# A change to a kernel

A Trainium2 kernel in Tile. Each change is traced through the code before it is run; then its result is given, and at the end why.

## The inputs

From the reference program:

~~~python
D_MODEL = 1024
BATCH = 1
SEQ = 1024
DEPTH = 1
CHUNK = 64
CONV_WIDTH = D_MODEL
CONV_GROUPS = 16
CONV_K = 3
LRU_WIDTH = D_MODEL
LRU_HEADS = 16
LRU_HEAD_DIM = LRU_WIDTH // LRU_HEADS
LRU_CONV_K = 4
LRU_C = 8.0
D_FF = ((-(-8 * D_MODEL // 3)) + 255) // 256 * 256
RMS_EPS = 1e-6
IN_WIDTHS = (CONV_WIDTH, CONV_WIDTH, CONV_WIDTH, LRU_WIDTH, LRU_WIDTH, D_MODEL, D_MODEL)
IN_TOTAL = sum(IN_WIDTHS)
SPLIT_POINTS = tuple(int(v) for v in np.cumsum(IN_WIDTHS)[:-1])
kernel_name = "hybrid_shortconv_rglru_gated_merge"
_drawn_inputs = setup_inputs
def setup_inputs(seed: int = 0) -> dict:
    key = jax.random.key(seed)
    ks = jax.random.split(key, 24)
    f32 = jnp.float32
    nrm = lambda k, shape, fan_in: jax.random.normal(k, shape, f32) * (fan_in ** -0.5)
    x = jax.random.normal(ks[0], (BATCH, SEQ, D_MODEL), f32)
    ln1_g = 1.0 + 0.02 * jax.random.normal(ks[1], (DEPTH, D_MODEL), f32)
    w_in = nrm(ks[2], (DEPTH, D_MODEL, IN_TOTAL), D_MODEL)
    conv_a_w = nrm(ks[3], (DEPTH, CONV_K, CONV_WIDTH), CONV_K)
    conv_b_w = nrm(ks[4], (DEPTH, LRU_CONV_K, LRU_WIDTH), LRU_CONV_K)
    conv_b_b = 0.02 * jax.random.normal(ks[5], (DEPTH, LRU_WIDTH), f32)
    lru_wa = nrm(ks[6], (DEPTH, LRU_HEADS, LRU_HEAD_DIM, LRU_HEAD_DIM), LRU_HEAD_DIM)
    lru_ba = 0.02 * jax.random.normal(ks[7], (DEPTH, LRU_WIDTH), f32)
    lru_wx = nrm(ks[8], (DEPTH, LRU_HEADS, LRU_HEAD_DIM, LRU_HEAD_DIM), LRU_HEAD_DIM)
    lru_bx = 0.02 * jax.random.normal(ks[9], (DEPTH, LRU_WIDTH), f32)
    u = jax.random.uniform(ks[10], (DEPTH, LRU_WIDTH), f32, 0.9, 0.999)
    s = u ** (1.0 / LRU_C)
    lru_lambda = jnp.log(s) - jnp.log1p(-s)
    w_out_a = nrm(ks[11], (DEPTH, CONV_WIDTH, D_MODEL), CONV_WIDTH)
    w_out_b = nrm(ks[12], (DEPTH, LRU_WIDTH, D_MODEL), LRU_WIDTH)
    gate_bias = 0.02 * jax.random.normal(ks[13], (DEPTH, 2, D_MODEL), f32)
    w_o = nrm(ks[14], (DEPTH, D_MODEL, D_MODEL), D_MODEL)
    ln2_g = 1.0 + 0.02 * jax.random.normal(ks[15], (DEPTH, D_MODEL), f32)
    w_ffn_gate = nrm(ks[16], (DEPTH, D_MODEL, D_FF), D_MODEL)
    w_ffn_up = nrm(ks[17], (DEPTH, D_MODEL, D_FF), D_MODEL)
    w_ffn_down = nrm(ks[18], (DEPTH, D_FF, D_MODEL), D_FF)
    final_g = 1.0 + 0.02 * jax.random.normal(ks[19], (D_MODEL,), f32)
    return {"x": x, "ln1_g": ln1_g, "w_in": w_in, "conv_a_w": conv_a_w,
            "conv_b_w": conv_b_w, "conv_b_b": conv_b_b, "lru_wa": lru_wa,
            "lru_ba": lru_ba, "lru_wx": lru_wx, "lru_bx": lru_bx,
            "lru_lambda": lru_lambda, "w_out_a": w_out_a, "w_out_b": w_out_b,
            "gate_bias": gate_bias, "w_o": w_o, "ln2_g": ln2_g,
            "w_ffn_gate": w_ffn_gate, "w_ffn_up": w_ffn_up,
            "w_ffn_down": w_ffn_down, "final_g": final_g}
def setup_inputs(seed=0):
    import zlib
    import numpy as np
    out = dict(_drawn_inputs(seed))
    spreads = {}
    factors = {'ln1_g': 2.743,
     'lru_ba': 59.662,
     'lru_bx': 54.703,
     'gate_bias': 8.0,
     'ln2_g': 12.072,
     'final_g': 8.047,
     'conv_b_b': 4.791}
    for name, (base, spread) in spreads.items():
        noise = np.random.default_rng([zlib.crc32(name.encode()), seed]).standard_normal(out[name].shape)
        drawn = base * np.exp(spread * noise) if base else spread * noise
        out[name] = __import__('jax').numpy.asarray(drawn.astype(out[name].dtype))
    for name, factor in factors.items():
        out[name] = (out[name] * factor).astype(out[name].dtype)
    return out
~~~

## The kernel

This version passes the check below.

~~~python
from collections import deque
from contextlib import ExitStack
import concourse.bass as bass
import concourse.tile as tile
from concourse import mybir
from concourse._compat import with_exitstack
from concourse.masks import make_identity
F32 = mybir.dt.float32
F32R = mybir.dt.float32r
AF = mybir.ActivationFunctionType
ALU = mybir.AluOpType
P = 128
T = 1024
D = 1024
KT = D // P
HN = 512
H0, H1 = slice(0, HN), slice(HN, T)
NFF = 22
EPS = 1e-6
NF, NW, NRAW, NSUM, NS, NT = 28, 6, 6, 3, 5, 10
LEAD = 5
PRIO = 400
GROUPS = ((0, 3), (3, 3), (6, 3))
LAST = 18
PIECES = ((0, 512), (512, 256), (768, 256))
V_CA, V_CB, V_CBB, V_BA, V_BX, V_LAM = 0, 24, 56, 64, 72, 80
V_GA, V_GB, V_G1, V_G2, V_GF = 88, 96, 104, 112, 120
NV = 128
PRODS = {
    "P1": ("A11", "B11", "a", True),
    "P5": ("S1", "T1", "c", True),
    "P6": ("S2", "T2", "b", False),
    "P2": ("A12", "B21", "a", False),
    "P7": ("S3", "T3", "b", False),
    "P4": ("A22", "T4", "b", False),
    "P3": ("S4", "B22", "c", False),
}
FORMS = ("B11", "T1", "T2", "B21", "T3", "T4", "B22")
@with_exitstack
def trunk(ctx: ExitStack, tc: tile.TileContext, xT, w_first, w_std, w_more, w_in, w_ob, w_oa, w_o, w_gu, wd0, wd1, wd2, w_dl,
          lru, vec, out):
    nc = tc.nc
    cp = ctx.enter_context(tc.tile_pool(name="cp", bufs=1))
    sb = ctx.enter_context(tc.tile_pool(name="sb", bufs=1))
    dr = ctx.enter_context(tc.tile_pool(name="dr", bufs=1, space=bass.MemoryType.DRAM))
    pp = ctx.enter_context(tc.tile_pool(name="pp", bufs=2, space=bass.MemoryType.PSUM))
    cnt = [0]
    def nm(s):
        cnt[0] += 1
        return f"{s}{cnt[0]}"
    def form(s):
        return sb.tile([P, 2, HN], F32R, tag="f", name=nm(s), bufs=NF)
    def wide(s, dt=F32):
        return sb.tile([P, T], dt, tag="f", name=nm(s), bufs=NF)
    def wtile(s):
        return sb.tile([P, 2, HN], F32R, tag="w", name=nm(s), bufs=NW)
    def raw_t(s):
        return sb.tile([P, HN], F32, tag="raw", name=nm(s), bufs=NRAW)
    def sum_t(s, dt=F32):
        return sb.tile([P, HN], dt, tag="sum", name=nm(s), bufs=NSUM)
    pool = {"s": tc.tile_pool(name="lp", bufs=1)}
    pool["now"] = pool["s"].__enter__()
    def second_pool():
        tick(1000)
        pool["s"].__exit__(None, None, None)
        pool["now"] = ctx.enter_context(tc.tile_pool(name="vp", bufs=1))
        pool["late"] = True
    def half(s, dt=F32):
        if "late" in pool:
            return sum_t(s, dt)
        return pool["now"].tile([P, HN], dt, tag="s", name=nm(s), bufs=NS)
    def late_t(s):
        return pool["now"].tile([P, T], F32, tag="v", name=nm(s), bufs=2)
    def tt(s):
        return sb.tile([P, T], F32, tag="t", name=nm(s), bufs=NT)
    def bank(tag):
        return pp.tile([P, HN], F32, tag=tag, name=nm("ps" + tag), bufs=2)
    sc = cp.tile([P, NV], F32, name="sc")
    nc.gpsimd.dma_start(sc, vec)
    ones_r = cp.tile([P, P], F32R, name="ones_r")
    nc.vector.memset(ones_r.bitcast(F32), 1.0)
    epst = cp.tile([P, 1], F32, name="epst")
    nc.vector.memset(epst, EPS)
    def col(base, c):
        return sc[:, base + c : base + c + 1]
    def split(src, hi, lo):
        nc.scalar.activation(hi, src, AF.Copy)
        nc.vector.tensor_sub(lo, src, hi.bitcast(F32))
    def split_w(src, s, n=HN):
        w = wtile(s)
        split(src, w[:, 0, :n], w[:, 1, :n])
        return w
    def mm(o, l, r, start, stop):
        nc.tensor.matmul(o, lhsT=l, rhs=r, start=start, stop=stop, skip_group_check=True)
    def sum_split(S, banks, tile_of):
        for h, b in zip((H0, H1), banks):
            hi, lo = tile_of("shi"), tile_of("slo")
            split(S[:, h], hi, lo)
            for i, s in enumerate((lo, hi)):
                mm(b, ones_r, s, i == 0, i == 1)
    def rstd(pst, R, v, y):
        n = pst.shape[-1]
        if n > 256:
            nc.scalar.activation(y, pst, AF.Ln, scale=1.0 / D, bias=epst[:, 0:1])
            nc.scalar.activation(y, y, AF.Exp, scale=-0.5)
        else:
            nc.scalar.activation(y, pst, AF.Sqrt, scale=1.0 / D, bias=epst[:, 0:1])
        nc.vector.tensor_scalar(v, pst, 1.0 / D, EPS, op0=ALU.mult, op1=ALU.add)
        if n <= 256:
            nc.vector.reciprocal(y, y)
        nc.vector.tensor_mul(v, v, y)
        nc.vector.scalar_tensor_tensor(v, v, -0.5, y, op0=ALU.mult, op1=ALU.mult)
        nc.vector.scalar_tensor_tensor(R, v, 1.5, y, op0=ALU.add, op1=ALU.mult)
    def form_steps(y, F, qs):
        def keep(n, q, src):
            f = form(n.lower())
            split(src, f[:, 0, :], f[:, 1, :])
            F[n][q] = f
        def b11(q):
            a, b = y[2 * q], y[2 * q + 1]
            keep("B11", q, a[:, H0])
            nc.vector.tensor_sub(a[:, H0], a[:, H0], a[:, H1])
        def b21(q):
            a, b = y[2 * q], y[2 * q + 1]
            keep("B21", q, b[:, H0])
            nc.vector.tensor_sub(b[:, H0], b[:, H0], a[:, H0])
        def t2(q):
            a, b = y[2 * q], y[2 * q + 1]
            nc.vector.tensor_add(a[:, H0], b[:, H1], a[:, H0])
            keep("T2", q, a[:, H0])
        def t1(q):
            keep("T1", q, y[2 * q][:, H0])
        def t3(q):
            a, b = y[2 * q], y[2 * q + 1]
            nc.vector.tensor_sub(a[:, H1], a[:, H1], b[:, H1])
            keep("T3", q, a[:, H1])
        def t4(q):
            keep("T4", q, y[2 * q + 1][:, H0])
        def b22(q):
            keep("B22", q, y[2 * q + 1][:, H1])
        return [[lambda q=q, f=f: f(q) for q in qs] for f in (b11, t1, t2, b21, t3, t4, b22)]
    seq = []
    class Pair:
        def __init__(self, w, F, nk, ev, c11=None):
            self.w, self.F, self.nk, self.ev, self.c11 = w, F, nk, ev, c11
            self.wf = {}
            self.raw = None
            self.classic = self.lone = False
            self.banks = {}
            self.before, self.after = {}, {}
    def add_stage(pairs, late=False):
        for i, p in enumerate(pairs):
            plist.append(p)
            full = [(p, x, 0, p.nk) for x in ("P1", "P5", "P6", "P2", "P7")]
            prev = add_stage.prev
            end = [] if prev is None else [(prev, x, 0, prev.nk) for x in ("P4", "P3")]
            if late and i < 2:
                p.classic, p.lone = True, i == 0
                part = [(p, x, 0, p.nk - 1) for x in ("P1", "P5", "P6")]
                if i == 0:
                    seq.extend(part[:2] + end[:1] + part[2:] + end[1:])
                else:
                    seq.extend(part)
                    for o in pairs[:2]:
                        seq.extend((o, x, o.nk - 1, o.nk) for x in ("P1", "P5", "P6"))
                    a, b = ([(o, x, 0, o.nk) for x in ("P2", "P7")] for o in pairs[:2])
                    seq.extend(a + b[:1] + end + b[1:])
            elif end:
                seq.extend(full[:2] + end[:1] + full[2:3] + end[1:] + full[3:])
            else:
                seq.extend(full)
            add_stage.prev = p
    add_stage.prev = None
    plist = []
    def end_stages():
        seq.extend((add_stage.prev, x, 0, add_stage.prev.nk) for x in ("P4", "P3"))
    def load_w(p):
        if p.raw is not None:
            return
        p.raw, p.sums = {}, {}
        order = ("A11", "A21", "A22", "A12") if p.lone else ("A11", "A22", "A21", "A12")
        for n in order:
            i = ("A11", "A12", "A21", "A22").index(n)
            p.raw[n] = raw_t("raw")
            nc.sync.dma_start(p.raw[n][:, : p.nk * P], p.w[:, i].rearrange("p k m -> p (k m)"))
    def left_form(p, x):
        n = PRODS[x][0]
        if n in p.wf:
            return
        c = p.nk * P
        load_w(p)
        if n == "A11" and p is not plist[-1]:
            load_w(plist[plist.index(p) + 1])
        r, s = p.raw, p.sums
        def add(t, a, b, n=n):
            nc.vector.tensor_add(t[:, :c], a[:, :c], b[:, :c])
            s[n] = t
        if n == "S1":
            add(sum_t("s"), r["A21"], r["A22"])
        if n == "S2":
            add(s["S1"], s["S1"], r["A11"])
        if n == "S4":
            add(s["S2"], s["S2"], r["A12"])
        if n == ("S2" if p.lone else "S3"):
            add(sum_t("s"), r["A11"], r["A21"], "S3")
        p.wf[n] = split_w((s[n] if n in s else r[n])[:, :c], "w" + n.lower(), c)
    bg = deque()
    def tick(n=1):
        for _ in range(n):
            if bg:
                bg.popleft()()
    def product(p, x, k0, k1):
        wn, bn, tag, opens = PRODS[x]
        if tag not in p.banks:
            p.banks[tag] = bank(tag)
        b, w = p.banks[tag], p.wf[wn]
        for k in range(k0, k1):
            f = p.F[bn][k]
            for n, (i, j) in enumerate(((1, 0), (0, 1), (0, 0))):
                mm(b, w[:, i, k * P : (k + 1) * P], f[:, j, :],
                   (opens or p.classic and x == "P6") and k == 0 and n == 0, k == p.nk - 1 and n == 2)
    def read_banks(p, x):
        b = p.banks
        if x == "P1":
            p.t = tt("ca"), tt("cb")
            if p.classic:
                nc.scalar.activation(p.t[1][:, H0], b["a"], AF.Copy)
            else:
                b["b"] = bank("b")
                nc.scalar.activation(b["b"], b["a"], AF.Copy, scale=-1.0)
        t0, t1 = p.t
        if x == "P5" and not p.classic:
            nc.scalar.activation(t1[:, H1], b["c"], AF.Copy)
        if x == "P6":
            if p.classic:
                nc.vector.tensor_sub(t0[:, H1], b["b"], t1[:, H0])
            else:
                nc.scalar.activation(t0[:, H1], b["b"], AF.Copy)
        if x == "P2":
            if p.c11:
                p.c11(0, t0[:, H0], b["a"])
            else:
                nc.scalar.activation(t0[:, H0], b["a"], AF.Copy)
        if x == "P7":
            if p.classic:
                nc.vector.tensor_sub(t1[:, H1], b["b"], t1[:, H0])
                nc.vector.tensor_sub(t1[:, H1], t1[:, H1], b["c"])
            else:
                nc.vector.tensor_sub(t1[:, H1], b["b"], t1[:, H1])
        if x == "P4":
            if p.classic:
                nc.vector.tensor_sub(t1[:, H0], b["b"], t1[:, H0])
            elif p.c11:
                p.c11(1, t1[:, H0], b["b"])
            else:
                nc.scalar.activation(t1[:, H0], b["b"], AF.Copy)
        if x == "P3":
            nc.vector.tensor_sub(t0[:, H1], b["c"], t0[:, H1])
    def evacuate(p, x):
        with tc.high_priority(offset=PRIO):
            read_banks(p, x)
        if x == "P3":
            p.ev(*p.t)
    def new_forms(nk=4):
        return {n: [None] * nk for n in FORMS}
    def at_last(pair, y, F, qs):
        early = 2 if len(qs) < len(F["B11"]) else 4
        for i, group in enumerate(form_steps(y, F, qs)):
            x = ("P5", "P5", "P2" if early == 2 else "P6", "P2", "P7", "P4", "P3")[i]
            if i < 2:
                group, rest = group[:early], group[early:]
                pair.after.setdefault("P2", []).extend(rest)
            pair.after.setdefault(x, []).extend(group)
    dsa = [dr.tile([P, T], F32, name=f"dsa{c}") for c in range(KT)]
    dsb = [dr.tile([P, T], F32, name=f"dsb{c}") for c in range(KT)]
    dya = [dr.tile([P, T], F32, name=f"dya{c}") for c in range(KT)]
    dyb = [dr.tile([P, T], F32, name=f"dyb{c}") for c in range(KT)]
    dmb = [dr.tile([P, T], F32, name=f"dmb{c}") for c in range(KT)]
    dx2 = [dr.tile([P, T], F32, name=f"dx2{c}") for c in range(KT)]
    dmi = [dr.tile([P, T], F32, name=f"dmi{c}") for c in range(NFF)]
    lam = sc[:, V_LAM : V_LAM + 8]
    sp = cp.tile([P, 8], F32, name="sp")
    e1 = cp.tile([P, 8], F32, name="e1")
    e2 = cp.tile([P, 8], F32, name="e2")
    e3 = cp.tile([P, 8], F32, name="e3")
    cpos = cp.tile([P, 8], F32, name="cpos")
    cneg = cp.tile([P, 8], F32, name="cneg")
    def softplus():
        nc.scalar.activation(e1, lam, AF.Abs)
        nc.scalar.activation(e1, e1, AF.Exp, scale=-1.0)
        nc.gpsimd.tensor_scalar(e2, e1, 2.0, None, op0=ALU.add)
        nc.vector.reciprocal(e2, e2)
        nc.gpsimd.tensor_mul(e1, e1, e2)
        nc.gpsimd.tensor_mul(e2, e1, e1)
        nc.gpsimd.tensor_scalar(e3, e2, 2.0 / 17, 2.0 / 15, op0=ALU.mult, op1=ALU.add)
        for d in (13, 11, 9, 7, 5, 3, 1):
            nc.gpsimd.tensor_mul(e3, e3, e2)
            nc.gpsimd.tensor_scalar(e3, e3, 2.0 / d, None, op0=ALU.add)
        nc.gpsimd.tensor_mul(e3, e3, e1)
        nc.gpsimd.tensor_scalar(sp, lam, -1.0, 0.0, op0=ALU.mult, op1=ALU.max)
        nc.gpsimd.tensor_add(sp, sp, e3)
        nc.gpsimd.tensor_scalar(cpos, sp, 8.0, None, op0=ALU.mult)
        nc.gpsimd.tensor_scalar(cneg, sp, -8.0, None, op0=ALU.mult)
    def conv_taps(u, src, base, nk, which=None):
        for k in which or range(nk - 1):
            sh = nk - 1 - k
            nc.vector.scalar_tensor_tensor(
                u[:, sh:], src[:, : T - sh], base(k), u[:, sh:], op0=ALU.mult, op1=ALU.add
            )
    hs = [None] * KT
    def lru_steps(c, xb):
        st = {}
        def conv():
            u = tt("u")
            st["u"] = u
            nc.scalar.activation(u, xb, AF.Identity, scale=col(V_CB + 24, c), bias=col(V_CBB, c))
            conv_taps(u, xb, lambda k: col(V_CB + 8 * k, c), 4, (0,))
        def conv2():
            conv_taps(st["u"], xb, lambda k: col(V_CB + 8 * k, c), 4, (1, 2))
        def weights():
            r = raw_t("lraw")
            nc.sync.dma_start(r[:, : 2 * P], lru[c].rearrange("p g m -> p (g m)"))
            w = pool["now"].tile([P, 2, 2 * P], F32R, tag="lw", name=nm("lw"), bufs=1)
            split(r[:, : 2 * P], w[:, 0], w[:, 1])
            st["w"] = w[:, 0], w[:, 1]
        def gates(h):
            u = st["u"]
            if h is H0:
                weights()
            hi, lo = st["uh"] = half("uh", F32R), half("ul", F32R)
            split(u[:, h], hi, lo)
        def gates2(h):
            (hi, lo), (whi, wlo) = st["uh"], st["w"]
            bs = bank("x"), bank("x")
            for g, b in enumerate(bs):
                gs = slice(g * P, (g + 1) * P)
                for n, (l, r) in enumerate(((wlo, hi), (whi, lo), (whi, hi))):
                    mm(b, l[:, gs], r, n == 0, n == 2)
            r, i = half("r"), half("i")
            nc.scalar.activation(r, bs[0], AF.Sigmoid, bias=col(V_BA, c))
            nc.scalar.activation(i, bs[1], AF.Sigmoid, bias=col(V_BX, c))
            st["r"], st["i"] = r, i
        def decay(h):
            r = st["r"]
            a, w = half("aa"), half("w")
            nc.scalar.activation(a, r, AF.Exp, scale=cneg[:, c : c + 1])
            nc.scalar.activation(r, r, AF.Tanh, scale=cpos[:, c : c + 1])
            nc.scalar.activation(w, a, AF.Square)
            nc.gpsimd.tensor_mul(st["i"], st["i"], st["u"][:, h])
            nc.vector.scalar_tensor_tensor(w, w, 1.0, r, op0=ALU.add, op1=ALU.mult)
            nc.scalar.activation(w, w, AF.Sqrt)
            st["a"], st["b"] = a, w
        def scan(h):
            u, a, w = st["u"], st["a"], st["b"]
            nc.vector.tensor_mul(w, w, st["i"])
            init = 0.0 if h is H0 else u[:, HN - 1 : HN]
            nc.vector.tensor_tensor_scan(u[:, h], a, w, init, op0=ALU.mult, op1=ALU.add)
            if h is H1:
                hs[c] = u
        return [conv, conv2, lambda: gates(H0), lambda: gates2(H0), lambda: decay(H0), lambda: scan(H0),
                lambda: gates(H1), lambda: gates2(H1), lambda: decay(H1), lambda: scan(H1)]
    def ev_xb(q):
        def f(t0, t1):
            for c, t in ((2 * q, t0), (2 * q + 1, t1)):
                bg.extend(lru_steps(c, t))
        return f
    def ev_g(q):
        def f(t0, t1):
            for t in (t0, t1):
                nc.scalar.activation(t[:, H1], t[:, H1], AF.Gelu_apprx_tanh)
            def step(c, t):
                nc.vector.tensor_mul(t, t, hs[c])
                nc.gpsimd.dma_start(dyb[c], t)
            bg.extend(lambda c=c, t=t: step(c, t) for c, t in ((2 * q, t0), (2 * q + 1, t1)))
        return f
    def gate_done(c, t, base, dst):
        nc.scalar.activation(t, t, AF.Sigmoid, bias=col(base, c))
        nc.gpsimd.dma_start(dst[c], t)
    def ev_gate(q, base, dst):
        def f(t0, t1):
            for i, t in enumerate((t0, t1)):
                nc.scalar.activation(t[:, H1], t[:, H1], AF.Sigmoid, bias=col(base, 2 * q + i))
                nc.gpsimd.dma_start(dst[2 * q + i], t)
        return f
    def c11_act(func, base=None, q=0):
        def f(i, dst, src):
            if base is None:
                nc.scalar.activation(dst, src, func)
            else:
                nc.scalar.activation(dst, src, func, bias=col(base, 2 * q + i))
        return f
    cx = {}
    def ev_c(q):
        def f(t0, t1):
            cx[q] = t0, t1
        return f
    def ev_x(q):
        def f(t0, t1):
            def step(i, t):
                c, s = 2 * q + i, cx[q][i]
                nc.vector.tensor_mul(s, s, t)
                nc.scalar.activation(t, s, AF.Copy, scale=col(V_CA + 16, c))
            def step2(i, t):
                conv_taps(t, cx[q][i], lambda k: col(V_CA + 8 * k, 2 * q + i), 3)
                if i == 1:
                    cx[q] = t0, t1
            for i, t in enumerate((t0, t1)):
                bg.append(lambda i=i, t=t: step(i, t))
                bg.append(lambda i=i, t=t: step2(i, t))
        return f
    def ev_b(q):
        def f(t0, t1):
            def step(i, t):
                nc.vector.tensor_mul(t, t, cx[q][i])
                nc.gpsimd.dma_start(dya[2 * q + i], t)
            bg.extend(lambda i=i, t=t: step(i, t) for i, t in enumerate((t0, t1)))
        return f
    xs, wfs, h1 = [], [], []
    std = [[bank(t), bank(t)] for t in "abc"]
    sums = [bank("x"), bank("x")]
    for _ in range(10):
        nc.tensor.matmul(sums[0][:, :P], lhsT=ones_r, rhs=ones_r, start=True, stop=True)
    raws = []
    def load_first(k):
        x = tt("x")
        src = xT[k * P : (k + 1) * P, :]
        r = raw_t("raw")
        if k == 0:
            nc.sync.dma_start(x[:, H0], src[:, H0])
            nc.scalar.dma_start(r[:, : 3 * P], w_first[k])
            nc.sync.dma_start(x[:, H1], src[:, H1])
        else:
            nc.sync.dma_start(r[:, : 3 * P], w_first[k])
            nc.sync.dma_start(x, src)
        xs.append(x)
        raws.append(r)
    def std_mm(k, w, cols, banks):
        hi, lo = h1[k]
        for h, b in zip((H0, H1), banks):
            for n, (l, r) in enumerate(((1, hi), (0, lo), (0, hi))):
                r2 = r if n != 1 else lo
                mm(b, w[:, l, cols], (hi, lo, hi)[n][:, h], k == 0 and n == 0, k == KT - 1 and n == 2)
    LAG = 2
    S = wide("S")
    def small(s, dt=F32):
        return pool["now"].tile([P, HN], dt, tag="s", name=nm(s), bufs=NS)
    def first_mm(k):
        for n in range(3):
            std_mm(k, wfs[k], slice(n * P, (n + 1) * P), std[n])
    load_first(0)
    load_first(1)
    for k in range(KT):
        if k + 2 < KT:
            load_first(k + 2)
        x = xs[k]
        wfs.append(split_w(raws[k][:, : 3 * P], "wf", 3 * P))
        hi, lo = wide("h", F32R), wide("h", F32R)
        for hh in ((H0, H1) if k == 0 else (slice(0, T),)):
            nc.scalar.activation(hi[:, hh], x[:, hh], AF.Copy, scale=col(V_G1, k))
            nc.vector.scalar_tensor_tensor(
                lo[:, hh], x[:, hh], col(V_G1, k), hi[:, hh].bitcast(F32), op0=ALU.mult, op1=ALU.subtract
            )
        h1.append((hi, lo))
        if k == 0:
            nc.scalar.activation(S, x, AF.Square)
        else:
            for hh in (H0, H1):
                sq = small("sq")
                nc.scalar.activation(sq, x[:, hh], AF.Square)
                nc.vector.tensor_add(S[:, hh], S[:, hh], sq)
        if k == KT - 1:
            R = tt("R")
            sum_split(S, sums, lambda s: small(s, F32R))
            for h, b in zip((H0, H1), sums):
                rstd(b, R[:, h], small("v"), small("y"))
        if k >= LAG:
            first_mm(k - LAG)
    for k in range(KT - LAG, KT):
        first_mm(k)
    def std_out(c, banks):
        for h, b in zip((H0, H1), banks):
            g = small("sg")
            nc.vector.tensor_mul(g, b, R[:, h])
            nc.scalar.activation(g, g, AF.Sigmoid, bias=col(V_GA, c))
            nc.gpsimd.dma_start(dsa[c][:, h], g)
    def std_w(src, n=HN):
        r = raw_t("raw")
        nc.sync.dma_start(r[:, :n], src)
        return split_w(r[:, :n], "ws", n)
    w4 = [std_w(w_std[:, 4 * i : 4 * i + 4].rearrange("p k m -> p (k m)")) for i in range(2)]
    for c in (1, 2):
        std_out(c, std[c])
    last = [bank("b"), bank("b")]
    for k in range(KT):
        std_mm(k, w4[k // 4], slice((k % 4) * P, (k % 4 + 1) * P), last)
    more = [[bank(t), bank(t)] for t in "cx"]
    w5 = [std_w(w_more[i]) for i in range(4)]
    for k in range(KT):
        for n in range(2):
            std_mm(k, w5[k // 2], slice((2 * (k % 2) + n) * P, (2 * (k % 2) + n + 1) * P), more[n])
    F1 = new_forms()
    for k in range(KT):
        nc.vector.scalar_tensor_tensor(xs[k], xs[k], col(V_G1, k), R, op0=ALU.mult, op1=ALU.mult)
    std_out(3, last)
    std_out(0, std[0])
    steps = form_steps(xs, F1, range(4))
    softplus()
    pairs = []
    n_in = [0]
    def proj(ev, c11=None):
        pairs.append(Pair(w_in[n_in[0]], F1, 4, ev, c11))
        n_in[0] += 1
    for q in range(4):
        proj(ev_xb(q))
        proj(ev_c(q))
        proj(ev_x(q))
        proj(ev_b(q))
        proj(ev_g(q), c11_act(AF.Gelu_apprx_tanh))
    for q in range(3, 4):
        proj(ev_gate(q, V_GA, dsa), c11_act(AF.Sigmoid, V_GA, q))
    for q in range(4):
        proj(ev_gate(q, V_GB, dsb), c11_act(AF.Sigmoid, V_GB, q))
    add_stage(pairs)
    first_pair = pairs[0]
    def loads_before(pair, x, src, n0, n1, into):
        def f():
            for c in range(n0, n1):
                t = tt("y")
                nc.gpsimd.dma_start(t, src[c])
                into[c - n0] = t
        pair.before.setdefault(x, []).append(f)
    F2, y2 = new_forms(), [None] * KT
    pairs[-3].before.setdefault("P1", []).append(second_pool)
    loads_before(pairs[-2], "P7", dyb, 0, KT, y2)
    pairs[-1].before.setdefault("P1", []).append(lambda: at_last(pairs[-1], y2, F2, range(4)))
    def loaded(src, c0):
        ts = late_t("ld"), late_t("ld")
        for i, t in enumerate(ts):
            nc.gpsimd.dma_start(t, src[c0 + i])
        return ts
    def ev_ob(q):
        def f(t0, t1):
            for i, (t, s) in enumerate(zip((t0, t1), loaded(dsb, 2 * q))):
                nc.vector.tensor_mul(t, t, s)
                nc.gpsimd.dma_start(dmb[2 * q + i], t)
        return f
    pb = [Pair(w_ob[q], F2, 4, ev_ob(q)) for q in range(4)]
    add_stage(pb)
    F3, y3 = new_forms(), [None] * KT
    loads_before(pb[-2], "P7", dya, 0, KT, y3)
    pb[-1].before.setdefault("P1", []).append(lambda: at_last(pb[-1], y3, F3, range(4)))
    mg = [None] * KT
    F4 = new_forms()
    def ev_oa(q):
        def f(t0, t1):
            s = loaded(dsa, 2 * q)
            for i, t in enumerate((t0, t1)):
                nc.vector.tensor_mul(t, t, s[i])
            s = loaded(dmb, 2 * q)
            for i, t in enumerate((t0, t1)):
                nc.vector.tensor_add(t, t, s[i])
                mg[2 * q + i] = t
            if q == 3:
                for group in form_steps(mg, F4, (3,)):
                    for g in group:
                        g()
        return f
    pa_ = [Pair(w_oa[q], F3, 4, ev_oa(q)) for q in range(4)]
    add_stage(pa_)
    pa_[-1].before.setdefault("P1", []).append(lambda: at_last(pa_[-1], mg, F4, range(3)))
    F5, h2, S2 = new_forms(), [None] * KT, {}
    def ev_o(q):
        def f(t0, t1):
            xs_ = loaded([xT[m * P : (m + 1) * P, :] for m in range(KT)], 2 * q)
            for i, (t, x) in enumerate(zip((t0, t1), xs_)):
                m = 2 * q + i
                nc.vector.tensor_add(x, x, t)
                nc.scalar.activation(t, x, AF.Copy, scale=col(V_G2, m))
                h2[m] = t
                nc.gpsimd.dma_start(dx2[m], x)
                if m == 0:
                    S2[0] = pool["now"].tile([P, T], F32, name="S2")
                for h in (H0, H1):
                    if m == 0:
                        nc.scalar.activation(S2[0][:, h], x[:, h], AF.Square)
                    else:
                        sq = sum_t("sq")
                        nc.scalar.activation(sq, x[:, h], AF.Square)
                        nc.vector.tensor_add(S2[0][:, h], S2[0][:, h], sq)
            if q == 3:
                for group in form_steps(h2, F5, (3,)):
                    for g in group:
                        g()
        return f
    po = [Pair(w_o[q], F4, 4, ev_o(q)) for q in range(4)]
    add_stage(po, late=True)
    po[-1].before.setdefault("P1", []).append(lambda: at_last(po[-1], h2, F5, range(3)))
    gs = {}
    def norm2():
        S, st = S2[0], {}
        def parts():
            st["hi"], st["lo"] = (pool["now"].tile([P, T], F32R, tag="v", name=nm(s), bufs=2) for s in ("nh", "nl"))
            split(S, st["hi"], st["lo"])
        def sums():
            st["b"] = bank("x"), bank("x")
            for h, b in zip((H0, H1), st["b"]):
                for i, s in enumerate((st["lo"], st["hi"])):
                    mm(b, ones_r, s[:, h], i == 0, i == 1)
        def root():
            st["y"] = y = late_t("ny")
            for h, b in zip((H0, H1), st["b"]):
                nc.scalar.activation(y[:, h], b, AF.Ln, scale=1.0 / D, bias=epst[:, 0:1])
        def root2():
            st["v"] = v = late_t("nv")
            nc.scalar.activation(st["y"], st["y"], AF.Exp, scale=-0.5)
            for h, b in zip((H0, H1), st["b"]):
                nc.vector.tensor_scalar(v[:, h], b, 1.0 / D, EPS, op0=ALU.mult, op1=ALU.add)
        def newton():
            v, y = st["v"], st["y"]
            nc.vector.tensor_mul(v, v, y)
            nc.vector.scalar_tensor_tensor(v, v, -0.5, y, op0=ALU.mult, op1=ALU.mult)
        def newton2():
            nc.vector.scalar_tensor_tensor(S, st["v"], 1.5, st["y"], op0=ALU.add, op1=ALU.mult)
        bg.extend((parts, sums, root, root2, newton, newton2))
    def ev_fg(i):
        def f(t0, t1):
            gs[i] = t0, t1
            def silu(t):
                for h in (H0, H1):
                    nc.vector.tensor_mul(t[:, h], t[:, h], S2[0][:, h])
                nc.scalar.activation(t, t, AF.Silu)
            def scale(t):
                nc.vector.tensor_mul(t, t, S2[0])
            bg.extend(lambda g=g, t=t: g(t) for g in (silu, scale) for t in (t0, t1))
        return f
    def ev_fu(i):
        def f(t0, t1):
            def step(n, t):
                nc.vector.tensor_mul(t, t, gs[i][n])
                nc.gpsimd.dma_start(dmi[2 * i + n], t)
            bg.extend(lambda n=n, t=t: step(n, t) for n, t in enumerate((t0, t1)))
        return f
    pf = []
    for i in range(NFF // 2):
        pf.append(Pair(w_gu[2 * i], F5, 4, ev_fg(i)))
        pf.append(Pair(w_gu[2 * i + 1], F5, 4, ev_fu(i)))
    add_stage(pf, late=True)
    pf[1].after.setdefault("P6", []).append(norm2)
    x2 = [None] * KT
    NL = NFF - LAST
    ml, mids, wl = [None] * NL, [None] * NL, [None] * KT
    prev = pf
    pds = []
    for gi, ((q0, n), w) in enumerate(zip(GROUPS, (wd0, wd1, wd2))):
        F, y = new_forms(n), [None] * (2 * n)
        def ev_d(q, gi=gi):
            def f(t0, t1):
                for i, (t, s) in enumerate(zip((t0, t1), loaded(dx2, 2 * q))):
                    m = 2 * q + i
                    nc.vector.tensor_add(t, t, s)
                    if gi < len(GROUPS) - 1:
                        nc.gpsimd.dma_start(dx2[m], t)
                    else:
                        x2[m] = t
            return f
        loads_before(prev[-2], "P7", dmi, 2 * q0, 2 * (q0 + n), y)
        if gi == len(GROUPS) - 1:
            loads_before(prev[-1], "P6", dmi, LAST, NFF, ml)
        prev[-1].before.setdefault("P1", []).append(
            lambda p=prev[-1], y=y, F=F, n=n: at_last(p, y, F, range(n)))
        pds.append([Pair(w[q], F, n, ev_d(q)) for q in range(4)])
        add_stage(pds[-1])
        prev = pds[-1]
    end_stages()
    def mid_split(j):
        hi, lo = wide("mh", F32R), wide("ml", F32R)
        split(ml[j], hi, lo)
        mids[j] = hi, lo
    def wl_split(m):
        r = raw_t("raw")
        nc.sync.dma_start(r, w_dl[m])
        wl[m] = form("wl")
        split(r, wl[m][:, 0], wl[m][:, 1])
    for j in range(NL):
        pds[-1][0].after.setdefault(("P7", "P4", "P3", "P3")[j], []).append(lambda j=j: mid_split(j))
    for m in range(KT):
        x = ("P1", "P5", "P5", "P6", "P6", "P2", "P2", "P7")[m]
        pds[-1][-1].after.setdefault(x, []).append(lambda m=m: wl_split(m))
    ones_f = ones_r.bitcast(F32)
    parts = {}
    class Piece:
        def __init__(self, o, n):
            self.o, self.n = o, n
            self.xs, self.sq, self.steps = [], [], []
        def product(self, m, tag):
            o, n = self.o, self.n
            p = bank(tag)[:, :n]
            for i in range(NL):
                hi, lo = mids[i]
                for z, (l, r) in enumerate(((1, hi), (0, lo), (0, hi))):
                    mm(p, wl[m][:, l, i * P : (i + 1) * P], r[:, o : o + n], i == 0 and z == 0, i == NL - 1 and z == 2)
            x = x2[m][:, o : o + n]
            nc.vector.tensor_add(x, x, p)
            self.xs.append(x)
            q = wide("sq")[:, :n]
            nc.scalar.activation(q, x, AF.Square)
            self.sq.append(q)
            if 2 < m < 6 if o + n == T else m > 1:
                nc.vector.tensor_add(self.sq[0], self.sq[0], self.sq.pop(1))
        def norm(self):
            n = self.n
            q = bank("x")
            if n > 256:
                q = q[:, :n]
                for i, s in enumerate(self.sq):
                    mm(q, ones_f, s, i == 0, i == len(self.sq) - 1)
                y, v, t = (wide("r")[:, :n] for _ in range(3))
                rstd(q, y, v, t)
            else:
                with tc.high_priority(offset=PRIO):
                    y = self.by_tokens(q)
            self.steps = [lambda m=m: self.step(m, y) for m in range(KT)]
        def by_tokens(self, q):
            n = self.n
            nb = n // P
            for b in range(nb):
                for i, s in enumerate(self.sq):
                    mm(q[:, b : b + 1], s[:, b * P : (b + 1) * P], ones_f[:, :1], i == 0, i == len(self.sq) - 1)
            r, v, t = (cp.tile([P, nb], F32, name=nm("r")) for _ in range(3))
            rstd(q[:, :nb], r, v, t)
            dg = wide("dg")[:, :n]
            for b in range(nb):
                nc.vector.tensor_scalar(dg[:, b * P : (b + 1) * P], ident, r[:, b : b + 1], None, op0=ALU.mult)
            R = bank("a" if self is parts[-1] else "x")[:, :n]
            mm(R, ones_f, dg, True, True)
            return R
        def step(self, m, R):
            o, n = self.o, self.n
            if m % 2 == 0:
                self.tile = wide("o")
            i = m % 2
            dst = self.tile[:, i * n : (i + 1) * n]
            nc.vector.scalar_tensor_tensor(dst, self.xs[m], col(V_GF, m), R, op0=ALU.mult, op1=ALU.mult)
            if i:
                dma = nc.sync if m % 4 == 1 else nc.scalar
                dma.dma_start(
                    out[(m - 1) * P : (m + 1) * P, o : o + n].rearrange("(i p) t -> p i t", p=P),
                    self.tile[:, : 2 * n].rearrange("p (i t) -> p i t", i=2),
                )
    parts = [Piece(*a) for a in PIECES]
    def ahead(ms):
        def f():
            for m in ms:
                parts[0].product(m, "ax"[m % 2])
        return f
    pds[-1][-1].after.setdefault("P7", []).append(ahead((0, 1)))
    pds[-1][-1].after.setdefault("P4", []).append(ahead((2, 3)))
    for group in steps[:2]:
        for g in group:
            g()
    for x, group in zip(("P1", "P5", "P6", "P2", "P7"), steps[2:]):
        first_pair.after.setdefault(x, []).extend(group)
    first_pair.after["P1"].insert(0, lambda: std_out(4, more[0]))
    first_pair.after["P1"].insert(1, lambda: std_out(5, more[1]))
    order = [(p, x) for p, x, k0, k1 in seq]
    wi = [0]
    def feed(upto):
        while wi[0] < min(upto, len(order)):
            left_form(*order[wi[0]])
            wi[0] += 1
    feed(LEAD + 1)
    for i, (p, x, k0, k1) in enumerate(seq):
        if k0 == 0:
            for f in p.before.pop(x, ()):
                f()
        product(p, x, k0, k1)
        if k1 == p.nk:
            evacuate(p, x)
        feed(i + 2 + LEAD)
        if k1 == p.nk:
            for f in p.after.pop(x, ()):
                f()
        tick(1)
    ident = wide("ident")[:, :P]
    make_identity(nc, ident)
    for i, p in enumerate(parts):
        for m in range(len(p.xs), KT):
            p.product(m, "bca"[m % 3])
            if i and m == 2:
                parts[i - 1].norm()
            for d in parts[:i]:
                if d.steps:
                    d.steps.pop(0)()
    for p in parts:
        if p is parts[-1]:
            p.norm()
        for f in p.steps:
            f()
def kernel(x, ln1_g, w_in, conv_a_w, conv_b_w, conv_b_b, lru_wa, lru_ba, lru_wx, lru_bx, lru_lambda,
           w_out_a, w_out_b, gate_bias, w_o, ln2_g, w_ffn_gate, w_ffn_up, w_ffn_down, final_g):
    import numpy as np
    import concourse.bacc as bacc
    from concourse.bass_utils import run_bass_kernel_spmd
    def cols(a):
        a = np.asarray(a)
        return a.reshape(-1, KT, P).transpose(2, 0, 1).reshape(P, -1)
    def chunks(w):
        w = np.asarray(w)
        k, n = w.shape
        return w.reshape(k // P, P, n // P, P).transpose(2, 1, 0, 3)
    def paired(w, tiles, k0=0, nk=None):
        w = w[np.asarray(tiles)]
        nk = w.shape[2] // 2 if nk is None else nk
        w = w[:, :, 2 * k0 : 2 * (k0 + nk)]
        w = w.reshape(-1, 2, P, nk, 2, P).transpose(0, 2, 1, 4, 3, 5)
        return np.ascontiguousarray(w).reshape(-1, P, 4, nk, P)
    vec = np.concatenate(
        [cols(a) for a in (conv_a_w[0], conv_b_w[0], conv_b_b[0], lru_ba[0], lru_bx[0], lru_lambda[0],
                           gate_bias[0], ln1_g[0], ln2_g[0], final_g)], axis=1)
    wi = chunks(w_in[0])
    C_B, C_C, C_X, C_XB, C_G, C_GA, C_GB = range(0, 56, 8)
    first = np.ascontiguousarray(wi[C_GA : C_GA + 3].transpose(2, 1, 0, 3)).reshape(KT, P, 3 * P)
    tiles = []
    for q in range(4):
        for c in (C_XB, C_C, C_X, C_B, C_G):
            tiles += [c + 2 * q, c + 2 * q + 1]
    tiles += list(range(C_GA + 6, C_GA + 8)) + list(range(C_GB, C_GB + 8))
    wg, wu, wd = chunks(w_ffn_gate[0]), chunks(w_ffn_up[0]), chunks(w_ffn_down[0])
    pg, pu = paired(wg, range(NFF)), paired(wu, range(NFF))
    wdl = wd[:, :, LAST:]
    wa, wx = np.asarray(lru_wa)[0], np.asarray(lru_wx)[0]
    lru = np.zeros((KT, P, 2, P), wa.dtype)
    for c in range(KT):
        for g, w in enumerate((wa, wx)):
            lru[c, :64, g, :64] = w[2 * c]
            lru[c, 64:, g, 64:] = w[2 * c + 1]
    arrays = {
        "xT": np.ascontiguousarray(np.asarray(x)[0].T),
        "w_first": first,
        "w_std": np.ascontiguousarray(wi[C_GA + 3]),
        "w_more": np.ascontiguousarray(wi[C_GA + 4 : C_GA + 6].reshape(2, P, 4, 2, P).transpose(2, 1, 3, 0, 4)).reshape(4, P, 4 * P),
        "w_in": paired(wi, tiles),
        "w_ob": paired(chunks(w_out_b[0]), range(KT)),
        "w_oa": paired(chunks(w_out_a[0]), range(KT)),
        "w_o": paired(chunks(w_o[0]), range(KT)),
        "w_gu": np.ascontiguousarray(np.stack([pg, pu], axis=1)).reshape(NFF, P, 4, 4, P),
        "wd0": paired(wd, range(KT), *GROUPS[0]),
        "wd1": paired(wd, range(KT), *GROUPS[1]),
        "wd2": paired(wd, range(KT), *GROUPS[2]),
        "w_dl": np.ascontiguousarray(wdl).reshape(KT, P, -1),
        "lru": lru,
        "vec": np.ascontiguousarray(vec),
    }
    nc = bacc.Bacc("TRN2", target_bir_lowering=False, num_devices=1)
    args = [nc.dram_tensor(f"in_{n}", a.shape, mybir.dt.from_np(a.dtype), kind="ExternalInput").ap()
            for n, a in arrays.items()]
    o = nc.dram_tensor("out_0", (D, T), F32, kind="ExternalOutput").ap()
    with tile.TileContext(nc) as tc:
        trunk(tc, *args, o)
    r = run_bass_kernel_spmd(nc, [{f"in_{n}": a for n, a in arrays.items()}], core_ids=[0])
    return np.ascontiguousarray(r.results[0]["out_0"].T)[None]
~~~

## The check

Each version is built for the chip and then run in the instruction-level simulator with its race detector on. The run must end, and the outputs must be finite and agree with the reference within bounds. A version can fail by a data race, a semaphore race, a deadlock, NaN or inf, wrong values, a read of memory that it has not written, or a refusal by the build. The simulator fills memory that was never written with NaN and refuses most reads of bytes that still belong to an earlier tile. Tile gives a tile its slot at its first write; tiles of one tag take their slots in the order in which the code first writes them, while other ready work may be reordered; a deadlock over slots is found when the kernel is built.

## Change 1, to the kernel above

~~~diff
--- before.py
+++ after.py
@@ -35,6 +35,7 @@
     "P4": ("A22", "T4", "b", False),
     "P3": ("S4", "B22", "c", False),
 }
+LAST_READ = {"P2": (0, 0), "P7": (1, 1), "P4": (1, 0), "P3": (0, 1)}
 FORMS = ("B11", "T1", "T2", "B21", "T3", "T4", "B22")
 @with_exitstack
 def trunk(ctx: ExitStack, tc: tile.TileContext, xT, w_first, w_std, w_more, w_in, w_ob, w_oa, w_o, w_gu, wd0, wd1, wd2, w_dl,
@@ -138,7 +139,26 @@
             keep("T4", q, y[2 * q + 1][:, H0])
         def b22(q):
             keep("B22", q, y[2 * q + 1][:, H1])
+        if qs is None:
+            return keep
         return [[lambda q=q, f=f: f(q) for q in qs] for f in (b11, t1, t2, b21, t3, t4, b22)]
+    def last_row(y, F, q, i, h):
+        keep = form_steps(y, F, None)
+        a, b = y[2 * q], y[2 * q + 1]
+        if (i, h) == (0, H0):
+            keep("B11", q, a[:, H0])
+        if (i, h) == (1, H0):
+            keep("B21", q, b[:, H0])
+        if (i, h) == (0, H1):
+            nc.vector.tensor_sub(a[:, H0], a[:, H0], a[:, H1])
+            keep("T1", q, a[:, H0])
+            nc.vector.tensor_add(a[:, H0], b[:, H1], a[:, H0])
+            keep("T2", q, a[:, H0])
+            nc.vector.tensor_sub(a[:, H1], a[:, H1], b[:, H1])
+            keep("T3", q, a[:, H1])
+            nc.vector.tensor_sub(b[:, H0], b[:, H0], a[:, H0])
+            keep("T4", q, b[:, H0])
+            keep("B22", q, b[:, H1])
     seq = []
     class Pair:
         def __init__(self, w, F, nk, ev, c11=None):
@@ -148,6 +168,7 @@
             self.classic = self.lone = False
             self.banks = {}
             self.before, self.after = {}, {}
+            self.block = None
     def add_stage(pairs, late=False):
         for i, p in enumerate(pairs):
             plist.append(p)
@@ -156,15 +177,16 @@
             end = [] if prev is None else [(prev, x, 0, prev.nk) for x in ("P4", "P3")]
             if late and i < 2:
                 p.classic, p.lone = True, i == 0
-                part = [(p, x, 0, p.nk - 1) for x in ("P1", "P5", "P6")]
+                part = [(p, x, 0, p.nk - (x != "P1")) for x in ("P1", "P5", "P6")]
                 if i == 0:
                     seq.extend(part[:2] + end[:1] + part[2:] + end[1:])
                 else:
                     seq.extend(part)
+                    a, b = ([(o, x, 0, o.nk) for x in ("P2", "P7")] for o in pairs[:2])
+                    seq.extend(a[:1])
                     for o in pairs[:2]:
-                        seq.extend((o, x, o.nk - 1, o.nk) for x in ("P1", "P5", "P6"))
-                    a, b = ([(o, x, 0, o.nk) for x in ("P2", "P7")] for o in pairs[:2])
-                    seq.extend(a + b[:1] + end + b[1:])
+                        seq.extend((o, x, o.nk - 1, o.nk) for x in ("P5", "P6"))
+                    seq.extend(a[1:] + b[:1] + end + b[1:])
             elif end:
                 seq.extend(full[:2] + end[:1] + full[2:3] + end[1:] + full[3:])
             else:
@@ -259,7 +281,10 @@
     def evacuate(p, x):
         with tc.high_priority(offset=PRIO):
             read_banks(p, x)
-        if x == "P3":
+            if p.block and x in LAST_READ:
+                i, h = LAST_READ[x]
+                p.block(i, (H0, H1)[h], p.t[i])
+        if x == "P3" and not p.block:
             p.ev(*p.t)
     def new_forms(nk=4):
         return {n: [None] * nk for n in FORMS}
@@ -560,12 +585,30 @@
             for i, t in enumerate((t0, t1)):
                 nc.vector.tensor_add(t, t, s[i])
                 mg[2 * q + i] = t
-            if q == 3:
-                for group in form_steps(mg, F4, (3,)):
-                    for g in group:
-                        g()
-        return f
+        return f
+    def by_blocks(pair, load, use):
+        order = [(0, H0), (1, H1), (1, H0), (0, H1)]
+        got = {}
+        def more(n):
+            if n < len(order):
+                v = got[n] = late_t("lb")
+                load(*order[n], v)
+        def block(i, h, t):
+            n = order.index((i, h))
+            use(i, h, t, got[n])
+            more(n + 2)
+        pair.block = block
+        pair.before.setdefault("P2", []).append(lambda: (more(0), more(1)))
+    def oa_load(i, h, v):
+        nc.gpsimd.dma_start(v[:, H0], dsa[6 + i][:, h])
+        nc.gpsimd.dma_start(v[:, H1], dmb[6 + i][:, h])
+    def oa_use(i, h, t, v):
+        mg[6 + i] = t
+        nc.vector.tensor_mul(t[:, h], t[:, h], v[:, H0])
+        nc.vector.tensor_add(t[:, h], t[:, h], v[:, H1])
+        last_row(mg, F4, 3, i, h)
     pa_ = [Pair(w_oa[q], F3, 4, ev_oa(q)) for q in range(4)]
+    by_blocks(pa_[3], oa_load, oa_use)
     add_stage(pa_)
     pa_[-1].before.setdefault("P1", []).append(lambda: at_last(pa_[-1], mg, F4, range(3)))
     F5, h2, S2 = new_forms(), [None] * KT, {}
@@ -587,12 +630,23 @@
                         sq = sum_t("sq")
                         nc.scalar.activation(sq, x[:, h], AF.Square)
                         nc.vector.tensor_add(S2[0][:, h], S2[0][:, h], sq)
-            if q == 3:
-                for group in form_steps(h2, F5, (3,)):
-                    for g in group:
-                        g()
         return f
     po = [Pair(w_o[q], F4, 4, ev_o(q)) for q in range(4)]
+    def o_load(i, h, v):
+        nc.gpsimd.dma_start(v[:, H0], xT[(6 + i) * P : (7 + i) * P, h])
+    def o_use(i, h, t, v):
+        m, x = 6 + i, v[:, H0]
+        h2[m] = t
+        nc.vector.tensor_add(x, x, t[:, h])
+        nc.scalar.activation(t[:, h], x, AF.Copy, scale=col(V_G2, m))
+        last_row(h2, F5, 3, i, h)
+        nc.gpsimd.dma_start(dx2[m][:, h], x)
+        def square():
+            sq = v[:, H1]
+            nc.scalar.activation(sq, x, AF.Square)
+            nc.vector.tensor_add(S2[0][:, h], S2[0][:, h], sq)
+        bg.append(square)
+    by_blocks(po[3], o_load, o_use)
     add_stage(po, late=True)
     po[-1].before.setdefault("P1", []).append(lambda: at_last(po[-1], h2, F5, range(3)))
     gs = {}
~~~

### Trace

1. The diff, in order.
 - `LAST_READ` maps P2, P7, P4, P3 to (tile, half).
 - `form_steps` returns `keep` when `qs is None`. `last_row` builds the seven forms of one row (tag "f", 28 slots) block by block.
 - `Pair.block` is new.
 - `add_stage(late)` runs P1 of the first two pairs over all k, and moves pair 0's P2 ahead of the last-k pieces of P5 and P6 (banks a, b, c).
 - `evacuate` calls `p.block` and skips `ev` when a block exists.
 - `ev_oa` and `ev_o` lose their q == 3 form loops.
 - `by_blocks`, `oa_load`, `oa_use`, `o_load`, `o_use` work on tag "v" (2 slots), DRAM tiles dsa, dmb, dx2, tensor xT, `S2[0]` and `bg`.

2. Is each block final when its hook runs? `pa_[3]` and `po[3]` are not classic and have no c11. P2 writes `t0[:, H0]`, P7 finishes `t1[:, H1]`, P4 writes `t1[:, H0]`, P3 does `nc.vector.tensor_sub(t0[:, H1], b["c"], t0[:, H1])`. `LAST_READ` gives (0,H0), (1,H1), (1,H0), (0,H1). No later `read_banks` branch reads or writes a half already handed over, so in-place scaling is harmless. The `order` list has the same sequence, and `slice` objects compare by value, so `order.index((i, h))` gives 0, 1, 2, 3.

3. Does `last_row` compute the same forms? The old order was b11, t1, t2, b21, t3, t4, b22.
 - At block (0,H0), `y[7]` is still None, but only `a` is used, for B11. At (1,H1) nothing runs. At (1,H0), B21 is taken from `b[:, H0]`.
 - At (0,H1): a0 −= a1 gives T1; a0 = b1 + a0 gives T2; a1 −= b1 gives T3; b0 −= a0 (now T2) gives T4; B22 is b1.
 - The old code also subtracted T2 from b0 after B21 was kept. T3 needs the raw a1, which the T1 step does not change. The values agree.

4. Are `F4[..][3]` entries present before use? The sequence around the boundary is pa3 P1, P5, (pa2 P4), P6, (pa2 P3), P2, P7; po0 P1 (k 0..3), P5 (0..2), pa3 P4, po0 P6 (0..2), pa3 P3; po1 P1 (0..3), P5, P6 (0..2); po0 P2; last k of P5, P6 for both; po0 P7; po1 P2; po0 P4, P3; po1 P7.
 - po0 P1 at k=3 reads B11[3], kept in the P2 evacuation. B11[2] comes from the P2 `after` hook. Both precede it.
 - po0 P2 reads B21[3], made at P4, and P5/P6 at k=3 read T1[3], T2[3], made at P3. All are earlier. Every product still covers k 0..3 once.

5. Does early P1 evacuation or early P2 spoil bank "a"? P1 stops at k=3, then ACT copies `b["a"]` into `t1[:, H0]`. P2 (opens False) adds into the same bank, and the copy-then-write order is a tracked dependency. No other start matmul enters that bank in between: each tag gives po0 and po1 separate banks. The PSUM page of the Trainium skill says a `first_mm` clears the whole bank's bits, so this separation is what counts. Classic P6, P7 and P4 still subtract `t1[:, H0]` = P1, unaltered until P4. Tags a, b, c hold at most two banks: pa3's a is free after P2, its b after P4, its c after P3, each before po1 needs its second.

6. Can tag "f" deadlock? F3 holds 28 during pa3. Allocated against released:
 - P5: B11 and T1 for q 0,1, 4 against 8.
 - P2: B11[3], then q2's B11 and T1, three T2, three B21, 13 against 16.
 - P7: three T3, 16 against 20.
 - P4: B21[3] then three T4, 20 against 24.
 - P3: five forms then three B22, 28 against 28.
 The releases are pa3's own products, which depend on no F4 form. No cycle.

7. Tag "t", 10 slots: mg takes 8; po0's `t1` (P1) is the 9th. Then po1's `t1` is the 10th if its P1 precedes po0's `t0`; on the printed order pa3's P3 comes first, po1 P1 next, and po0's `t0` is first written at P2, so `t0` is the 11th. The even mg tiles are released after T3, the odd ones after B22, and neither waits on po. The 11th and 12th therefore get slots. The h2/pf0/pf1 case has the same count.

8. Tag "v" with the deferred `square`: `block` calls `use`, then `more(n + 2)`, so lb2's load is emitted before `square` of lb0 is. Does lb2 take lb0's bytes too early? A release depends on all accessors of the tile, including the later `square`. Does `square` wait on lb2? It reads lb0, writes lb0's `v[:, H1]`, and updates `S2[0]`; none involves lb2. `bg` is empty before po3 (earlier work drained by `tick(1000)`, and ob, oa and o do not extend it), so the `tick(1)` of the P2 iteration emits it. Likewise P7, P4, P3. The wait resolves.

9. Does norm2 see all of `S2[0]`? Square 3 is emitted in the po3 P3 iteration. `norm2` is queued after pf1 P6 completes, later in `seq`. pf0's silu steps are appended at its P3, behind the six norm2 entries in the FIFO `bg`. S2 itself was created in `ev_o(0)`.

10. Writers of loaded bytes: dsa[6], dsa[7] by `ev_gate(3, V_GA, dsa)`; dmb[6], dmb[7] by `ev_ob(3)`; xT is an input. Both halves of `v` are loaded in `oa_load`; in `o_use`, `v[:, H1]` is written by the Square before it is read. dx2[6], dx2[7] are stored in two halves each, covering 1024 columns, before `ev_d` loads them. In the new hooks all operands are SBUF on VectorE and ScalarE, and SBUF or DRAM on DMA; no GpSimd compute touches PSUM.

11. Left forms: `order` loses repeated entries that return early, and pair 0's P2 moves only ahead of other entries that return early, so first uses keep their sequence A11, S1, S2, A12, S3. Tags "raw" and "sum" see the same order, and "sum" loses the q == 3 squares. Tag "w" (6) now frees both A11 tiles before A12 needs a slot. Nothing tightens; SBUF does not grow.

12. Forecast: no fault stands. The riskiest access is the delayed `square` on a "v" tile after its successor's load was emitted; `bg.append(square)` followed by the same iteration's `tick(1)`, with release after all accessors, closes it. A remaining doubt is slot scheduling under the raised priority. The version should pass.

Verdict before the run: it passes the check (chance of passing: 85 in 100).

### Result

The version passed the check.

## Why change 1 passed

A near version deadlocked:

~~~text
DeadlockException: Deadlock detected!
Tile ld1099_6725 (needed by I-6727, InstDMACopy from kernel.py::564) is waiting for a slot of tag 'v' of pool 'vp' (bufs=2); all of that tag's slots are held by lb1084_6635, lb1085_6637.
Tile raw1089_6657 (needed by I-6658, InstDMACopy from kernel.py::207) is waiting for a slot of tag 'raw' of pool 'sb' (bufs=6); all of that tag's slots are held by raw1061_6496, raw1062_6498, raw1063_6500, raw1064_6502, raw1087_6653, raw1088_6655.
If the tiles on a line above must be live at the same time, raise bufs= for their tag or give some of them another tag.
  line 912, in kernel: with tile.TileContext(nc) as tc:
~~~

From that version to this one:

~~~diff
--- before.py
+++ after.py
@@ -599,5 +599,5 @@
             more(n + 2)
         pair.block = block
-        pair.before.setdefault("P5", []).append(lambda: (more(0), more(1)))
+        pair.before.setdefault("P2", []).append(lambda: (more(0), more(1)))
     def oa_load(i, h, v):
         nc.gpsimd.dma_start(v[:, H0], dsa[6 + i][:, h])
~~~

Rule, from the code and the message: tag "v" has two slots, granted in order of first write, and a slot returns only after every accessor of its tile.

The easiest break is the `lb` prefetch against `loaded` in the previous pair's `ev_o(2)`. In `seq`, po3 P5 precedes po2 P3, and po3 P2 follows it. With `setdefault("P5", [])`, `lb1084` and `lb1085` take both slots before `ev_o(2)` writes its first `ld`. The first `lb` is last read by the deferred `square`: `nc.vector.tensor_add(S2[0][:, h], S2[0][:, h], sq)`, where `sq = v[:, H1]`. That in-place add follows `ev_o(2)`'s adds into `S2[0]`, which need data from the waiting `ld`. So `ld` waits for `lb`, and `lb` for `ld`.

The message shows `ld1099` waiting with those two holders. It does not name the stage; po3 is likely, because `oa_use` reads `lb` only in a multiply and an add that need nothing from `ev_oa(2)`. The `raw1089` line is likely downstream: later "sum" tiles queue behind the blocked squares.

`setdefault("P2", [])` runs after `ev_o(2)` has written its `ld` tiles, so these come first, finish and release.

On a chip. No chip run of this version is shown, and a pass in the simulator leaves that open.

The trace in hindsight. The forecast was right. Step 8 came closest: it follows the deferred `square` and releases after all accessors, but asks only about lb2. It does not test the prefetch against `ev_o(2)`'s `ld` tiles, nor the chain through `S2[0]`, so the risk the near run exposes was left unexamined. Step 4's sequence, with pa2 P3 before pa3 P2, holds the ordering that saves the same-shaped po case.

Step 7, "The even mg tiles are released after T3", is false for `mg[6]`: `last_row` then executes `nc.vector.tensor_sub(b[:, H0], b[:, H0], a[:, H0])`, so it is held until T4's subtraction. The conclusion stands. Step 6's counts of 4, 13, 16, 20 and 28 recount correctly. The pass settles step 12's doubt about slots for this build.

To carry over. When a prefetch takes all slots of a tag, list the other tiles of that tag first written between prefetch and last use, and check whether that last use, including a deferred accumulation, depends on them.
